# A change to a kernel

A Trainium2 kernel in raw Bass. Each change is traced through the code before it is run; then its result is given, and at the end why.

## The inputs

From the reference program:

~~~python
D_MODEL = 1024
BATCH = 1
SEQ = 512
DEPTH = 2
N_MIXERS = 2
N_HYENA = (DEPTH + 1) // 2
N_RWKV = DEPTH // 2
RMS_EPS = 1e-6
HY_ORDER = 2
HY_N_PROJ = HY_ORDER + 1
HY_SHORT_CONV = 3
HY_EMB = 33
HY_BANDS = (HY_EMB - 1) // 2
HY_FILTER_WIDTH = 64
HY_DECAY_TARGET = 1e-2
HY_FAST_DECAY_PCT = 0.3
HY_SLOW_DECAY_PCT = 1.5
RW_HEAD = 64
RW_HEADS = D_MODEL // RW_HEAD
RW_DECAY_LORA = 64
RW_ICLR_LORA = 64
RW_VRES_LORA = 32
RW_GATE_LORA = 128
RW_GN_EPS = RW_HEAD * 1e-5
RW_N_LERP = 6
D_FF = ((8 * D_MODEL // 3 + 255) // 256) * 256
FFN_CONV = 3
_first_inputs = first_inputs
_narrow_inputs = first_inputs
DEPTH_2 = 1
MLA_HEADS = 4
QK_NOPE_DIM = 64
QK_ROPE_DIM = 32
V_HEAD_DIM = 64
Q_RANK = D_MODEL // 4
KV_RANK = D_MODEL // 8
ROPE_BASE = 10000.0
Q_BLOCK = 128
SG_GROUPS = 4
SG_WIDTH = D_MODEL // 4
SG_CHUNK = 128
CONV_WIDTH = D_MODEL // 4
CONV_K = 3
POOL_WINDOWS = (2, 4, 8, 16)
POOL_WIDTH = D_MODEL // 4
POOL_GROUP = POOL_WIDTH // 4
N_BRANCH = 4
EPS = 1e-6
N_MOD = 6
def setup_inputs(seed=0):
    out = dict(first_inputs(seed))
    for name, value in second_inputs(seed + 1).items():
        if name != "x":
            out[name + "_2"] = value
    for name, value in third_inputs(seed + 2).items():
        if name != "x":
            out[name + "_3"] = value
    return out
def setup_inputs(seed=0):
    import zlib
    import numpy as np
    out = dict(_drawn_inputs(seed))
    spreads = {}
    factors = {'gate_b_2': 3.44,
     'b_dw_3': 5.614,
     'g_conv_ln_3': 3.853,
     'b_conv_ln_3': 3.636,
     'g_out_attn_3': 3.644,
     'g_out_conv_3': 3.742,
     'g_norm2_3': 2.696}
    for name, (base, spread) in spreads.items():
        noise = np.random.default_rng([zlib.crc32(name.encode()), seed]).standard_normal(out[name].shape)
        drawn = base * np.exp(spread * noise) if base else spread * noise
        out[name] = jnp.asarray(drawn.astype(out[name].dtype))
    for name, factor in factors.items():
        out[name] = (out[name] * factor).astype(out[name].dtype)
    return out
~~~

## The kernel

This version passes the check below. Parts that the changes do not touch are left out, as marked.

~~~python
from contextlib import ExitStack, nullcontext
import numpy as np
import concourse.bass as bass
from concourse import mybir
F32 = mybir.dt.float32
F32R = mybir.dt.float32r
I32 = mybir.dt.int32
ACT = mybir.ActivationFunctionType
ALU = mybir.AluOpType
AX = mybir.AxisListType
P = 128
S = 512
D = 1024
DT = D // P
# ... lines 15 to 50 left out
POFF, NPAR = {}, 0
# ... lines 52 to 93 left out
class Steps:
    def __init__(self, eng, sem):
        self.eng, self.sem, self.n = eng, sem, 0
    def go(self, ins):
        ins.then_inc(self.sem, 1)
        self.n += 1
    def carry(self):
        self.eng.sem_inc(self.sem, 1)
# ... lines 102 to 108 left out
    def tell(self, *sems):
        self.settle()
        for s in sems:
            self.eng.sem_inc(s, 1)
# ... lines 113 to 119 left out
        self.st, self.j, self.it, self.body = st, j, it, body
# ... lines 121 to 144 left out
def build(nc, d, out):
    ctx = ExitStack()
    with ctx:
        sems = {}
        def sem(name):
            if name not in sems:
                sems[name] = ctx.enter_context(nc.semaphore(name))
            return sems[name]
# ... lines 153 to 174 left out
        arena = sb("arena", [P, NT, S])
# ... lines 176 to 178 left out
        X = sb("X", [P, DT, S])
        with nc.sbuf_tensor("h_low", [P, DT, S], F32R) as h_low:
            pass
        H = sb("H", [P, DT, S])
        root = sb("root", [P, S])
        par = sb("par", [P, NPAR])
        cst = sb("cst", [P, NCST])
        gp = ctx.enter_context(nc.psum_tensor("gp", [P, BANKS, S], F32))
        aux = ctx.enter_context(nc.psum_tensor("aux", [P, BANKS, S], F32))
        def pcol(name, i=0):
            return par[:, bass.ds(POFF[name] + i, 1)]
# ... lines 190 to 197 left out
        x_ready = sem("x_ready")
# ... lines 199 to 201 left out
        sum_ready, stat_ready = sem("sum_ready"), sem("stat_ready")
        sq_ready, sq_folded = sem("sq_ready"), sem("sq_folded")
# ... lines 204 to 207 left out
        def slab_wait(pe, slab, it=None, per_it=0):
# ... lines 209 to 230 left out
        def split_act(act, slab, st, it=None, per_it=0):
# ... lines 232 to 262 left out
        def split_pe(pe, name, high, low, ksizes=None, before=None, body=8, beside=None, between=None, opening=0):
# ... lines 264 to 269 left out
            def passes(t, s, i, k):
# ... lines 271 to 273 left out
                for q, (wt, x) in enumerate(((w_high, high), (w_high, low), (w_low, high))):
# ... lines 275 to 289 left out
            for t in loop_tiles(pe, st, None, body):
# ... lines 291 to 296 left out
                for s, n in enumerate(kt):
# ... lines 298 to 307 left out
        def high_act(act, a, high, shift=None, keep=False):
            for k in range(DT):
                n_act.h += 1
                act.wait_ge(h_made, n_act.h)
                bias = None if shift is None else pcol("b_ada3", shift * DT + k)
                if keep:
                    a(nc.scalar.activation(H[:, k, :], H[:, k, :], ACT.Identity, bias=bias))
                if bias is None or keep:
                    nc.scalar.activation(high(k), H[:, k, :], ACT.Copy).then_inc(h_high, 1)
                else:
                    nc.scalar.activation(high(k), H[:, k, :], ACT.Identity, bias=bias).then_inc(h_high, 1)
        def split_h_dve(dve, v, high, low, make, shift=None):
            def lower(k):
                dve.wait_ge(h_high, n_dve.high + k + 1)
                if shift is None:
                    nc.vector.tensor_tensor(low(k), H[:, k, :], high(k).bitcast(F32), ALU.subtract).then_inc(h_ready, 1)
                else:
                    nc.vector.scalar_tensor_tensor(out=low(k), in0=H[:, k, :], scalar=pcol("b_ada3", shift * DT + k),
# ... lines 326 to 335 left out
        def split_norm_dve(dve, v, gain, parts, g0=0):
            n_dve.sums += 1
            n_dve.sq += DT
            dve.wait_ge(stat_ready, n_dve.sums)
            split_h_dve(dve, v, tiles_of(parts), tiles_of(parts, DT), lambda k: nc.vector.scalar_tensor_tensor(
                out=H[:, k, :], in0=X[:, k, :], scalar=pcol(gain, g0 + k), in1=root[:], op0=ALU.mult, op1=ALU.mult))
        def split_gain_act(k, gain, g0, high):
            nc.scalar.activation(high(k), X[:, k, :], ACT.Copy, scale=pcol(gain, g0 + k))
        def split_gain_dve(k, gain, g0, high, low):
            nc.vector.scalar_tensor_tensor(out=low(k), in0=X[:, k, :], scalar=pcol(gain, g0 + k),
                                           in1=high(k).bitcast(F32), op0=ALU.mult, op1=ALU.subtract).then_inc(h_ready, 1)
        def residual_gain_act(act, a, name, gain, g0, high, sq):
            base = n_act.x - DT
            def made(k):
                act.wait_ge(x_ready, base + k + 1)
                split_gain_act(k, gain, g0, high)
                nc.scalar.activation(sq(k), X[:, k, :], ACT.Square).then_inc(sq_ready, 1)
            n_act.x += DT
# ... lines 354 to 358 left out
        def residual_gain_dve(dve, v, name, bias, gain, g0, high, low, sq):
            def made(k):
                dve.wait_ge(sq_ready, n_dve.sq + k + 1)
                split_gain_dve(k, gain, g0, high, low)
                if k:
                    fold_dve(v, sq, k)
            for t in loop_tiles(dve, STAGE[name], v):
                consume_wait(dve, t)
                x = X[:, t.j, :]
                v.go(nc.vector.tensor_tensor(x, gp[:, t.bank, :], x, ALU.add) if bias is None else
                     nc.vector.scalar_tensor_tensor(out=x, in0=gp[:, t.bank, :], scalar=bias(t.j), in1=x,
                                                    op0=ALU.add, op1=ALU.add))
                v.tell(drained[t.bank], x_ready)
# ... lines 372 to 377 left out
        def inverse_root(act, a, scale, eps, bank=0, into=None):
            dst = root[:] if into is None else into
            n_act.sums += 1
            nc.scalar.preload_act_table_set("natural_log_exp_and_others")
            act.wait_ge(sum_ready, n_act.sums)
            a(nc.scalar.activation(dst, aux[:, bank, :], ACT.Ln, scale=scale, bias=const(eps) if eps else 0.0))
            nc.scalar.activation(dst, dst, ACT.Exp, scale=-0.5).then_inc(stat_ready, 1)
        def root_act(act, a):
            inverse_root(act, a, 1.0 / D, "eps")
        def root_dve(dve, v):
            n_dve.sums += 1
            n_dve.sq += DT
            dve.wait_ge(stat_ready, n_dve.sums)
# ... lines 391 to 394 left out
        def split_tile_dve(dve, v, src, high, low, done):
            v(nc.vector.tensor_copy(high, src))
            v.go(nc.vector.tensor_tensor(low, src, high, ALU.subtract))
# ... lines 398 to 403 left out
                eng.wait_ge(shared_done, st.shared0 + t.j + 1)
            else:
                eng.wait_ge(slab_done, st.slab0 + st.slabs)
        def shared_tile_done(t, last):
            if t.j < t.st.tiles - 1:
# ... lines 409 to 418 stand in the diff
                split_ahead_act(act, t)
            square(DT - 1)
        def norm_act(act, a, n, src, sq, src_wait, scale, eps="eps", root_wait=None, first=None):
            for k in range(n):
                if first and k == DT - 2:
                    split_first_act(act, first)
                src_wait(k)
                nc.scalar.activation(sq(k), src(k), ACT.Square).then_inc(sq_ready, 1)
            if root_wait:
                root_wait()
            inverse_root(act, a, scale, eps)
        def norm_pe(pe, n, sq):
            if n_pe.sums:
                pe.wait_ge(stat_ready, n_pe.sums)
            for k in range(n):
                n_pe.sq += 1
                pe.wait_ge(sq_ready, n_pe.sq)
                last = nc.tensor.matmul(aux[:, 0, :], ones, sq(k), start=(k == 0), stop=(k == n - 1))
            last.then_inc(sum_ready, 1)
            n_pe.sums += 1
        def folded_norm_pe(pe, sq, apart=True, added=None):
            if n_pe.sums:
                pe.wait_ge(stat_ready, n_pe.sums)
# ... lines 442 to 446 left out
            if apart:
                nc.tensor.matmul(aux[:, 0, :], ones, sq(DT - 2), start=added is None, stop=False)
                pe.wait_ge(sq_ready, n_pe.sq)
            nc.tensor.matmul(aux[:, 0, :], ones, sq(DT - 1), start=not apart, stop=True).then_inc(sum_ready, 1)
            n_pe.sums += 1
# ... lines 452 to 456 left out
        def folds_dve(dve, v, sq, n=DT - 1):
            for k in range(1, n):
                dve.wait_ge(sq_ready, n_dve.sq + k + 1)
                fold_dve(v, sq, k)
            v.tell(sq_folded)
        def norm_dve(dve, v, n, src, gain, dst, done):
            n_dve.sums += 1
            n_dve.sq += n
            dve.wait_ge(stat_ready, n_dve.sums)
            for k in range(n):
                nc.vector.scalar_tensor_tensor(out=dst(k), in0=src(k), scalar=gain(k), in1=root[:],
                                               op0=ALU.mult, op1=ALU.mult).then_inc(done, 1)
        n_pe, n_act, n_dve = Count(), Count(), Count()
        Xk, Hk = (lambda k: X[:, k, :]), (lambda k: H[:, k, :])
        def arena_tiles(base):
            return lambda k: arena[:, base + k, :]
        def x_wait(eng, count):
            base = count.x - DT
            def wait(k):
                if base >= 0:
                    eng.wait_ge(x_ready, base + k + 1)
# ... lines 478 to 480 left out
        def pre_norm_act(act, a, first=None):
            norm_act(act, a, DT, Xk, Hk, x_wait(act, n_act), 1.0 / D, first=first)
            n_act.x += DT
        def root_norm_act(act, a):
            norm_act(act, a, 0, None, None, None, 1.0 / D)
            n_act.x += DT
        def pre_norm_dve(dve, v, gain, g0=0):
            norm_dve(dve, v, DT, Xk, lambda k: pcol(gain, g0 + k), Hk, h_ready)
# ... lines 489 to 496 left out
        def residual_dve(dve, v, name, bias=None, body=8, sq=None, beside=None):
            st = STAGE[name]
            for t in loop_tiles(dve, st, v, body):
                consume_wait(dve, t)
                if bias is None:
                    ins = nc.vector.tensor_tensor(X[:, t.idx, :], gp[:, t.bank, :], X[:, t.idx, :], ALU.add)
                else:
                    ins = nc.vector.scalar_tensor_tensor(out=X[:, t.idx, :], in0=gp[:, t.bank, :],
                                                         scalar=bias(t.idx), in1=X[:, t.idx, :],
                                                         op0=ALU.add, op1=ALU.add)
                v.go(ins)
                v.tell(drained[t.bank], x_ready)
# ... lines 509 to 513 left out
        def copy_act(act, a, name, dst, func=ACT.Copy, bias=None, rows=P, done=None, body=8):
            st = STAGE[name]
            for t in loop_tiles(act, st, a, body):
# ... lines 517 to 519 left out
                kw = {} if bias is None else {"bias": bias(t.idx)}
# ... lines 521 to 563 left out
        def hyena_pe(pe):
            split_x = h_parts_before(pe)
            def beside(j):
                if j == 2:
                    pe.wait_ge(cst_in, 16)
                    folded_norm_pe(pe, arena_tiles(hX1), False)
# ... lines 570 to 604 left out
            pe.wait_ge(stat_ready, 1)
# ... lines 606 to 660 left out
        def hyena_act(act, a):
# ... lines 662 to 669 left out
            for k in range(DT):
                nc.scalar.activation(arena[:, hX1 + k, :], X[:, k, :], ACT.Square).then_inc(sq_ready, 1)
            n_act.x += DT
            split_first_act(act, "hy_in", 2)
            for t in loop_tiles(act, STAGE["hy_in"], a, body=24):
# ... lines 675 to 696 left out
                nc.scalar.activation(arena[:, hX1 + t.idx, :], z, ACT.Identity, scale=pcol("hy_conv_w", 24 + t.idx),
                                     bias=pcol("hy_conv_b", t.idx)).then_inc(hy_copied, 1)
# ... lines 699 to 847 left out
        ADA_GROUP = 4
        def ada_load(sp, i, it=None, per_it=0):
            if i >= 2:
                sp.wait_ge(ada_used, i - 1 if it is None else it * per_it + (i - 1))
            src = d["ada"][i] if it is None else d["ada"][i:][it * per_it]
            sp.dma_start(ADA_W[i % 2], src).then_inc(ada_in[i % 2], 16)
        def ada_dve(dve, v, i, it=None):
# ... lines 855 to 859 left out
            if i % ADA_GROUP == ADA_GROUP - 1:
                first = i - (ADA_GROUP - 1)
                sums = par[:, POFF["mod_sums3"]:POFF["mod_sums3"] + ADA_GROUP]
# ... lines 863 to 879 left out
        def ffn1_act(act, a, layer):
# ... lines 881 to 885 left out
            for t in loop_tiles(act, STAGE[f"up{layer}"], a):
                tmp, z = arena[:, ffT + t.j % 4, :], gp[:, t.bank, :]
                split_ahead_act(act, t)
                if t.it is None and t.j == 0:
                    root_act(act, a)
                    if layer:
                        act.wait_ge(ada_c, 16)
                        act.wait_ge(stat_ready, n_act.sums)
# ... lines 894 to 899 left out
                nc.scalar.activation(tmp, z, ACT.Identity, scale=ff_cols(layer, t, 1),
                                     bias=pcol("ff_conv_b", layer * 2 * F1T + t.idx)).then_inc(aff_ready, 1)
# ... lines 902 to 908 left out
            else:
                squares_beside_act(act, a, f"down{layer}", Xk, arena_tiles(ffX2), x_wait(act, n_act))
        def ffn1_dve(dve, v, layer):
            if layer == 0:
                dve.sem_inc(pair_done, 2)
# ... lines 914 to 1046 left out
        def rwkv_pe(pe):
# ... lines 1048 to 1050 left out
            for n, (w, out, slabs) in enumerate(((side[0], tiles[0], 0), (MU_W, tiles[1], 1), (side[1], tiles[2], 1),
# ... lines 1052 to 1056 left out
                for k in range(DT):
                    if n == 0 and k == 2:
                        folded_norm_pe(pe, arena_tiles(ffX2))
                    if n == 0:
                        pe.wait_ge(x_ready, DT + k + 1)
                    last = nc.tensor.matmul(dst, w[:, k, :], X[:, k, :], start=(k == 0), stop=(k == DT - 1))
                last.then_inc(lora_psum, 1)
                if slabs:
                    pe.wait_ge(lora_psum, F3 + n + 1)
                    pe.sem_inc(slab_done, slabs)
# ... lines 1067 to 1097 left out
            for name in ("rw_a2", "rw_w2"):
# ... lines 1099 to 1101 left out
                for t in loop_tiles(pe, st):
# ... lines 1103 to 1105 left out
                    src = arena[:, wTA, :] if name == "rw_a2" else root[half, :]
# ... lines 1107 to 1329 left out
        def rwkv_act(act, a):
# ... lines 1331 to 1358 left out
            for dst, src, func in ((root[:], RAW_W, ACT.Tanh), (RAW_G, RAW_G, ACT.Sigmoid)):
                nc.scalar.activation(dst, src, func).then_inc(lora_ready, 1)
# ... lines 1361 to 1384 left out
            def decays(nxt, d):
# ... lines 1386 to 1389 left out
                nc.scalar.activation(EX[d], EX[d], ACT.Exp, scale=-KAPPA).then_inc(rw_exp, 1)
# ... lines 1391 to 1427 left out
            def rates(p):
                if p == 2:
                    act.wait_ge(raw_copied, RAW)
                for x, bias in ((arena[:, wA + p, :], pcol("rw_a0", p)), (arena[:, wS + p, :], pcol("rw_w0", p)),
                                (arena[:, wS + DT + p, :], pcol("rw_w0", DT + p))):
                    nc.scalar.activation(x, x, ACT.Sigmoid, bias=bias).then_inc(rkv_ready, 1)
# ... lines 1434 to 1452 left out
            def deviations(i):
                act.wait_ge(rw_var, i + 1)
                nc.scalar.activation(NORMS[:, 32 * i:32 * i + 32], aux[:, 2 + i, 32 * i:32 * i + 32], ACT.Sqrt,
                                     scale=1.0 / HD, bias=const("gn_eps")).then_inc(rw_root2, 1)
# ... lines 1457 to 1469 left out
        def rwkv_pool(pool, g):
            cols = lambda name, at_, n: par[:, POFF[name] + at_:POFF[name] + at_ + DT].unsqueeze(2).broadcast_to((P, DT, n))
            gain = lambda n: cols("norm_mix", DT, n)
# ... lines 1473 to 1530 left out
        def rwkv_dve(dve, v):
# ... lines 1532 to 1742 left out
            def free(t):
                dve.wait_ge(yg_ready, t.j + 1)
                dve.sem_inc(drained[t.bank], 1)
# ... lines 1746 to 1784 left out
        def final_gain_act(act, a):
            base = n_act.x - DT
            def made(k):
                act.wait_ge(x_ready, base + k + 1)
                split_gain_act(k, "norm_mix_pre2", 0, tiles_of(bH))
                nc.scalar.activation(sq_x(k), X[:, k, :], ACT.Square).then_inc(sq_ready, 1)
                nc.scalar.activation(sq_g(k), X[:, k, :], ACT.Square, scale=pcol("final_norm", k)).then_inc(sq_ready, 1)
# ... lines 1792 to 1799 left out
        def final_gain_dve(dve, v, beside):
            def made(k):
                dve.wait_ge(sq_ready, n_dve.sq + 2 * k + 2)
# ... lines 1803 to 1806 left out
            for t in loop_tiles(dve, STAGE["down1"], v):
# ... lines 1808 to 1810 left out
                v.tell(drained[t.bank], x_ready)
# ... lines 1812 to 1825 left out
        def final_roots_act(act, a):
# ... lines 1827 to 1829 left out
            nc.scalar.activation(INV_1, LN_1, ACT.Exp, scale=-1.0).then_inc(final_ln, 1)
            nc.scalar.activation(ROOT_1, LN_1, ACT.Exp, scale=-0.5).then_inc(final_ln, 1)
            act.wait_ge(final_scaled, PAST + 2)
            nc.scalar.activation(LN_2, INV_1, ACT.Ln, scale=1.0 / D, bias=const("eps")).then_inc(final_ln, 1)
            act.wait_ge(final_scaled, PAST + 3)
            nc.scalar.activation(COMB, LN_2, ACT.Exp, scale=-0.5).then_inc(final_ln, 1)
# ... lines 1836 to 1844 left out
        def final_norm_dve(dve, v, lo, hi):
            for k in range(lo, hi):
                nc.vector.scalar_tensor_tensor(out=X[:, k, :], in0=X[:, k, :], scalar=pcol("final_norm", k), in1=ROOT_1,
                                               op0=ALU.mult, op1=ALU.mult).then_inc(x_ready, 1)
# ... lines 1849 to 1854 left out
        def sum_pe(pe, n, src):
            pe.wait_ge(stat_ready, n_pe.sums)
            for k in range(n):
                last = nc.tensor.matmul(aux[:, 0, :], ones, src(k), start=(k == 0), stop=(k == n - 1))
            last.then_inc(sum_ready, 1)
            n_pe.sums += 1
        def mean_act(act, width):
            n_act.sums += 1
            act.wait_ge(sum_ready, n_act.sums)
            nc.scalar.activation(root[:], aux[:, 0, :], ACT.Copy, scale=1.0 / width).then_inc(stat_ready, 1)
        def centre_dve(dve, v, n, src):
            n_dve.sums += 1
            dve.wait_ge(stat_ready, n_dve.sums)
# ... lines 1868 to 1870 left out
        def scale_shift_dve(dve, v, n, src, gain, bias, dst, done):
            n_dve.sums += 1
            n_dve.sq += n
            dve.wait_ge(stat_ready, n_dve.sums)
            for k in range(n):
                v(nc.vector.scalar_tensor_tensor(out=dst(k), in0=src(k), scalar=gain(k), in1=root[:],
                                                 op0=ALU.mult, op1=ALU.mult))
                nc.vector.tensor_scalar(dst(k), dst(k), bias(k), None, ALU.add).then_inc(done, 1)
# ... lines 1879 to 1949 left out
        def attention_dve(dve, v, A, beside=None):
            def maximum(i):
# ... lines 1952 to 1956 left out
                else:
                    nc.vector.tensor_scalar(stat(n, 1), stat(n, 0), u.root, -1.0, ALU.mult, ALU.mult).then_inc(at_max, 1)
# ... lines 1959 to 1970 left out
        relu_ready, f_ready, o_sum = sem("relu_ready"), sem("f_ready"), sem("o_sum")
# ... lines 1972 to 2039 left out
        def two_pool(pool, g):
# ... lines 2041 to 2046 left out
            def add(b, k):
                pool.wait_ge(merged, (1 + (b == 0)) * DT + k + 1)
                pool.wait_ge(weighed, SCANNED + (b == 0) * DT + k + 1)
                nc.gpsimd.tensor_tensor(H[:, k, :], H[:, k, :], arena[:, bG + b * DT + k, :], ALU.add).then_inc(merged, 1)
# ... lines 2051 to 2057 left out
        def two_pe(pe):
            def beside(j):
                if j == 2:
                    final_sums_pe(pe)
                if j == 6:
                    norm_pe(pe, 2, bsq)
                if j == 8:
                    norm_pe(pe, 1, arena_tiles(bOUT + 2))
                if j == 10:
                    pe.wait_ge(in2_ready, 8)
                    sum_pe(pe, 2, arena_tiles(bV))
                if j == 13:
                    norm_pe(pe, 2, arena_tiles(bOUT + 3))
# ... lines 2071 to 2079 left out
            def branch_tile(b, t, bank):
                made, st = (mla_out, sg_out, conv_out, pool_out)[b], STAGE[f"br2_{b}"]
                high, at_high, at_low = BRANCH[b]
                for k in range(2):
# ... lines 2084 to 2087 left out
                    for q, (wt, x) in enumerate(((w_high, high[:, at_high + k, :]), (w_high, br_low[:, at_low + k, :]),
# ... lines 2089 to 2136 left out
            pe.wait_ge(stat_ready, n_pe.sums)
# ... lines 2138 to 2161 left out
            folded_norm_pe(pe, arena_tiles(8))
            constants_pe(5)
            ffn2_pe(pe, 2, lambda j: folded_norm_pe(pe, arena_tiles(8), False) if j == 5 else None)
            folded_norm_pe(pe, arena_tiles(8), added=root[:])
            constants_pe(3)
        def post_norm_act(act, a, name, ready):
            for t in loop_tiles(act, STAGE[name], a):
# ... lines 2169 to 2172 left out
                nc.scalar.activation(arena[:, 8 + t.j, :], arena[:, t.j, :], ACT.Square).then_inc(sq_ready, 1)
            norm_act(act, a, 0, None, None, None, 1.0 / D)
        def post_gain_act(act, gain):
            base = n_act.x - DT
            for k in range(DT):
                act.wait_ge(x_ready, base + k + 1)
                nc.scalar.activation(fH[:, k, :], X[:, k, :], ACT.Copy, scale=pcol(gain, k)).then_inc(h_high, 1)
                nc.scalar.activation(arena[:, 8 + k, :], X[:, k, :], ACT.Square).then_inc(sq_ready, 1)
            n_act.x += DT
        def mean_error_act(act, a):
            n_act.sums += 1
            act.wait_ge(sum_ready, n_act.sums)
            a(nc.scalar.activation(root[:], aux[:, 0, :], ACT.Square, scale=1.0 / D, bias=const("eps")))
            nc.scalar.activation(root[:], root[:], ACT.Copy, scale=EPS * D / P).then_inc(stat_ready, 1)
        def post_norm_dve(dve, v, gain, after=None):
            n_dve.sums += 1
            n_dve.sq += DT
            dve.wait_ge(stat_ready, n_dve.sums)
            for k in range(DT):
                o = arena[:, k, :]
                v(nc.vector.scalar_tensor_tensor(out=o, in0=o, scalar=pcol(gain, k), in1=root[:],
                                                 op0=ALU.mult, op1=ALU.mult))
                nc.vector.tensor_tensor(X[:, k, :], X[:, k, :], o, ALU.add).then_inc(x_ready, 1)
                if after and k:
                    after(k - 1)
            if after:
                after(DT - 1)
            n_dve.x += DT
        def post_gain_dve(dve, v, gain):
            def lower(k):
                dve.wait_ge(h_high, n_dve.high + k + 1)
                split_gain_dve(k, gain, 0, tiles_of(fH), tiles_of(fH, DT))
            post_norm_dve(dve, v, "norm_mix_post2", lower)
            folds_dve(dve, v, arena_tiles(8), DT)
            n_dve.sums += 1
            n_dve.sq += DT
# ... lines 2209 to 2214 stand in the diff
                if t.j == 0:
                    final_roots_act(act, a)
                act.wait_ge(in2_scaled, PAST + t.j + 1)
                a.go(nc.scalar.activation(arena[:, t.j, :], gp[:, t.bank, :],
                                          ACT.Gelu_apprx_tanh if bU <= t.j < bCX else ACT.Copy))
                a.tell(drained[t.bank], in2_ready)
                if t.j == 2:
                    for k in range(3):
                        nc.scalar.activation(arena[:, bOUT + k, :], arena[:, bCQ + k, :], ACT.Square).then_inc(sq_ready, 1)
                if t.j == 6:
                    inverse_root(act, a, 1.0 / 256, "eps")
                if t.j == 8:
                    act.wait_ge(lat_ready, 2)
                    inverse_root(act, a, 1.0 / 128, "eps")
# ... lines 2229 to 2231 left out
                if t.j == 11:
                    act.wait_ge(ln_c, 1)
                    for k in range(2):
                        nc.scalar.activation(arena[:, bOUT + 3 + k, :], arena[:, bV + k, :], ACT.Square).then_inc(sq_ready, 1)
                if t.j == 13:
                    inverse_root(act, a, 1.0 / 256, "eps")
            def gates(name, first, free):
                for t in loop_tiles(act, STAGE[name], a, body=16):
# ... lines 2240 to 2243 left out
                    a.go(nc.scalar.activation(arena[:, bG + t.j, :], gp[:, t.bank, :], ACT.Sigmoid,
                                              bias=pcol("gate_b2", first + t.j)))
# ... lines 2246 to 2283 left out
            for k in range(DT):
                act.wait_ge(merged, 3 * DT + k + 1)
                nc.scalar.activation(bH[:, k, :], H[:, k, :], ACT.Copy).then_inc(out_high, 1)
            split_first_act(act, "out2", 2, 3)
            post_norm_act(act, a, "out2", o_ready)
            post_gain_act(act, "norm_ffn_pre2")
# ... lines 2290 to 2297 stand in the diff
                v(nc.vector.tensor_copy(ang, POS[RP].bitcast(I32)))
                v(nc.vector.tensor_scalar(ang, ang, const("invf")[RP], None, ALU.mult))
                v(nc.vector.tensor_copy(s, ang))
            elif step == 1:
                reduce_angle(v, nc.vector, s, t)
# ... lines 2303 to 2311 left out
        def two_dve(dve, v):
            def latent(n, base, gain):
                norm_dve(dve, v, n, arena_tiles(base), lambda k: pcol(gain, k), arena_tiles(base), lat_ready)
            for t in loop_tiles(dve, STAGE["in2"], v, body=16):
# ... lines 2316 to 2324 left out
                if t.j == 11:
                    centre_dve(dve, v, 2, arena_tiles(bV))
                if t.j == 14:
                    scale_shift_dve(dve, v, 2, arena_tiles(bV), lambda k: pcol("sg_ln_g2", k), lambda k: pcol("sg_ln_b2", k),
                                    arena_tiles(bV), ln_ready)
# ... lines 2330 to 2346 left out
            def pool_level(i, lv):
                x, lag = arena[:, bP + i, :], 1 << lv
                src = arena[:, bOUT + 2 + (lv - 1) % 2, :] if lv else x
                dst = arena[:, bOUT + 2 + lv % 2, :]
                v.go(nc.vector.tensor_copy(dst[:, 0:lag], src[:, 0:lag]))
                v(nc.vector.tensor_tensor(dst[:, lag:S], src[:, lag:S], src[:, 0:S - lag], ALU.add))
# ... lines 2353 to 2371 left out
            def gated(b):
                for t in loop_tiles(dve, STAGE[f"br2_{b}"]):
                    g, m = arena[:, bG + (b % 2) * DT + t.j, :], H[:, t.j, :]
# ... lines 2375 to 2378 left out
                    else:
                        v(nc.vector.tensor_tensor(g, gp[:, t.bank, :], g, ALU.mult))
                        dve.sem_inc(drained[t.bank], 1)
# ... lines 2382 to 2427 left out
            def out_low(k):
                dve.wait_ge(out_high, SCANNED + k + 1)
                nc.vector.tensor_tensor(bH[:, DT + k, :], H[:, k, :], bH[:, k, :].bitcast(F32),
# ... lines 2431 to 2440 left out
            folds_dve(dve, v, arena_tiles(8))
            dve.sem_inc(f_ready, 2)
# ... lines 2443 to 2445 left out
            for t in loop_tiles(dve, STAGE["ff2b_2"], v):
                o = arena[:, t.idx, :]
                dve.wait_ge(o_ready, DT + t.j + 1)
                consume_wait(dve, t)
                v.go(nc.vector.tensor_tensor(o, gp[:, t.bank, :], o, ALU.add))
# ... lines 2451 to 2457 stand in the diff
        SELM = lambda qb: arena[:, 34 + qb, 0:(qb + 1) * P]
        SCORE, WORK = arena[:, 38, :], arena[:, 40, :]
        REL = lambda n: arena[:, 39 + 2 * (n % 2), :]
        ROOT_AT = arena[:, 39, :]
        IW = arena[:, 45, 0:4 * AH]
# ... lines 2463 to 2484 left out
        in3_at = lambda tile: IN3.index(tile) + 1
# ... lines 2486 to 2503 left out
        pair_stat = lambda i, kind: root[:, 8 * (i % 2) + 2 * kind:8 * (i % 2) + 2 * kind + 2]
# ... lines 2505 to 2526 left out
            return [n for (tile, _), heads in table.items() if tile == j for n in heads]
        TAPS = range(OWN_TAPS, CONVK - 1)
        cv_quad, cv_prod = f_comb, hy_ready
        cv_in, cv_freed = x_in[0:2], lora_ready
        CV_IN0, CV_FREED0 = 16, 3
# ... lines 2532 to 2537 stand in the diff
            split_pool(pool, g, run, AHEAD, 11)
            g(nc.gpsimd.memset(POOL_PAD[:, 0:CONVK - 1], 0.0))
            def product(i, pad):
                pool.wait_ge(in3_ready, in3_at(dCG + i))
                g(nc.gpsimd.tensor_tensor(pad[:, CONVK - 1:], arena[:, dCA + i, :], arena[:, dCG + i, :], ALU.mult))
# ... lines 2543 to 2566 left out
            for i in range(2):
                for q, at_ in enumerate(QUAD_AT[i]):
# ... lines 2569 to 2589 left out
                pool.wait_ge(cv_sq, USED + k + 1)
                g(nc.gpsimd.tensor_tensor(CV_SQ(k), CV_SQ(k), CV_SQ(k - 1), ALU.add))
            g.tell(cv_folded)
            pool.wait_ge(cv_stat, USED + 2)
            for k in range(4):
# ... lines 2595 to 2601 stand in the diff
                    g, w = k % 4, POFF["iw3"] + k * AH
                    last = nc.tensor.matmul(aux[g * GROUP:(g + 1) * GROUP, 1, :], par[:, w:w + GROUP], H[:, k, :],
                                            start=(k < 4), stop=(k >= 4), skip_group_check=True)
                last.then_inc(iw_psum, 1)
            def index_weights_turned():
# ... lines 2607 to 2613 left out
            pe.wait_ge(stat_ready, n_pe.sums)
# ... lines 2615 to 2624 left out
            def index(heads):
                for n in heads:
                    qb, h = n // AH + 1, n % AH
                    if n == 0:
                        pe.wait_ge(ro_ready, 5)
                    if n == 2 * AH:
                        pe.wait_ge(ro_ready, len(ROTATED))
                    if n >= 3:
                        pe.wait_ge(ix_relu, n - 2)
                    nc.tensor.matmul(ix_bank(n)[:, 0:(qb + 1) * P], arena[half(h), dIQ + h // 2, qb * P:(qb + 1) * P],
                                     arena[half(h), dIK, 0:(qb + 1) * P], start=True, stop=True).then_inc(ix_psum, 1)
            def head_sums_of(i):
                n_pe.sq += 1
                pe.wait_ge(sq_ready, n_pe.sq)
# ... lines 2639 to 2662 left out
            def beside_in3b(j, k):
                if (j, k) in IN3B_TURN:
                    turn(IN3B_TURN[j, k])
                if (j, k) in IN3B_INDEX:
                    index(IN3B_INDEX[j, k])
# ... lines 2668 to 2672 left out
            for t in loop_tiles(pe, st):
                bank_wait(pe, t)
                for k in range(DT):
# ... lines 2676 to 2682 left out
                    if (t.j, k) in V3_INDEX:
                        index(V3_INDEX[t.j, k])
                    last = nc.tensor.matmul(gp[:, t.bank, :], H[:, k, t.j * P:(t.j + 1) * P],
# ... lines 2686 to 2692 left out
            def channel_sum(n, src):
                pe.wait_ge(cv_folded, USED + n + 1)
                nc.tensor.matmul(aux[:, 3, :], ones, src, start=True, stop=True).then_inc(cv_sum, 1)
# ... lines 2696 to 2722 left out
            folded_norm_pe(pe, Hk)
# ... lines 2724 to 2782 left out
        def out3_pe(pe, channel_sum):
# ... lines 2784 to 2801 left out
            for t in tiles[0:RING]:
                products(t, range(4, DT)).then_inc(slab_done, 1)
            for t in tiles[RING:]:
                bank_wait(pe, t)
                slab_wait(pe, st.slab0 + t.j)
# ... lines 2807 to 2813 stand in the diff
                    w = (n // AH + 2) * P
                    act.wait_ge(ix_psum, n + 1)
                    if n >= 2:
                        act.wait_ge(ix_used, n - 1)
                    nc.scalar.activation(REL(n)[:, 0:w], ix_bank(n)[:, 0:w], ACT.Relu).then_inc(ix_relu, 1)
            def keep(t, tile):
                dst, src = arena[:, tile, :], gp[:, t.bank, :]
                if dQ <= tile < dV:
                    i = tile - dQ
                    a.go(nc.scalar.activation(dst, src, ACT.Copy, scale=pcol("g_q3" if i < 4 else "g_k3")))
                    if i >= 2:
                        act.wait_ge(hd_sq, i - 1)
                    a.go(nc.scalar.activation(hsq(i), src, ACT.Square))
                    a.tell(drained[t.bank], in3_ready, sq_ready)
                else:
                    a.go(nc.scalar.activation(dst, src, ACT.Sigmoid if dCG <= tile < dIQ else ACT.Copy))
                    a.tell(drained[t.bank], in3_ready)
            round_masks_act(a, mask3)
            nc.scalar.preload_act_table_set("sigmoid_and_others")
# ... lines 2833 to 2852 left out
            for t in loop_tiles(act, STAGE["in3b"]):
                relus(relus_of(IN3B_INDEX, t.j))
                if t.j == 11:
                    act.wait_ge(hd_sq, 2 * AH // 2)
                    nc.scalar.activation(HST, aux[:, 0, 0:4 * 2 * AH], ACT.Sqrt, scale=1.0 / HD,
                                         bias=const("eps")).then_inc(hd_root, 1)
# ... lines 2859 to 2882 left out
            def root_of(dst, src):
                a(nc.scalar.activation(dst, src, ACT.Ln, scale=1.0 / 512, bias=const("eps")))
                return nc.scalar.activation(dst, dst, ACT.Exp, scale=-0.5)
# ... lines 2886 to 2891 left out
            def square(k, done):
                nc.scalar.activation(CV_SQ(k), arena[:, dCV + k, :], ACT.Square).then_inc(done, 1)
            def beside(i):
                if i == 0:
                    taps(20, len(TAPS))
                if i in (2, 6):
                    act.wait_ge(cv_prod, i // 4 + 1)
                    a.go(nc.scalar.activation(arena[:, dCV + 2 + i // 4, :], aux[:, 3, :], ACT.Identity,
                                              bias=pcol("b_dw3", 2 + i // 4)))
# ... lines 2901 to 2914 left out
            nc.scalar.preload_act_table_set("natural_log_exp_and_others")
# ... lines 2916 to 2918 left out
            for k in range(4):
                act.wait_ge(cl_ready, k + 1)
                a(nc.scalar.activation(arena[:, dCV + k, :], arena[:, dCV + k, :], ACT.Silu, scale=pcol("g_conv_ln3", k),
                                       bias=pcol("b_conv_ln3", k)))
                square(k, cv_silu)
            nc.scalar.preload_act_table_set("natural_log_exp_and_others")
            channel_root(2)
            pre_norm_act(act, a, "ff1a_3")
# ... lines 2927 to 2930 left out
        def pairs_act(act, beside):
            def exp(i):
# ... lines 2933 to 2935 left out
                for h in range(2):
                    nc.scalar.activation(arena[:, chances(i) + h, 0:nk_of(i)], gp[:, 2 * (i % 2) + h, 0:nk_of(i)], ACT.Exp,
                                         bias=pair_stat(i, 1)[:, h:h + 1], scale=head_root(i, 1, h),
# ... lines 2939 to 2957 left out
        def pairs_dve(dve, v, beside):
            def maximum(i):
                dve.wait_ge(at_score, PAIR0 + i + 1)
                v(nc.vector.tensor_reduce(pair_stat(i, 0), gp[:, score_banks(i), 0:nk_of(i)], AX.X, ALU.max))
# ... lines 2962 to 2974 left out
        def modulated_norm_dve(dve, v, gain, high, low, shift=None):
            n_dve.sums += 1
            n_dve.sq += DT
            dve.wait_ge(stat_ready, n_dve.sums)
            split_h_dve(dve, v, high, low, lambda k: nc.vector.scalar_tensor_tensor(
                out=H[:, k, :], in0=X[:, k, :], scalar=pcol(gain, k), in1=root[:], op0=ALU.mult, op1=ALU.mult), shift)
        def gated_residual_dve(dve, v, name, gate, body=8, sq=None):
            for t in loop_tiles(dve, STAGE[name], v, body):
# ... lines 2983 to 2986 left out
                v.tell(drained[t.bank], x_ready)
# ... lines 2988 to 2990 left out
        def three_dve(dve, v):
# ... lines 2992 to 3017 left out
            def scores(qb):
                sc = SCORE[:, 0:(qb + 1) * P]
                for h in range(AH):
# ... lines 3021 to 3028 left out
                    dve.sem_inc(ix_used, 1)
# ... lines 3030 to 3128 left out
        def store(sp):
            for k in range(DT):
                sp.wait_ge(x_ready, DT * (X_UPDATES - 1) + k + 1)
                sp.dma_start(out[k], X[:, k, :]).then_inc(out_stored, 16)
# ... lines 3133 to 3182 left out
        def _(sp):
            w = d["weights"]
            sp.dma_start(par[:], d["par"]).then_inc(par_in, 16)
            for k in range(DT // 2):
                sp.dma_start(X[:, 2 * k:2 * k + 2, :], d["x"][:, 2 * k:2 * k + 2, :]).then_inc(x_in[k], 16)
# ... lines 3188 to 3444 left out
~~~

## The check

Each version is built for the chip and then run in the instruction-level simulator with its race detector on. The run must end, and the outputs must be finite and agree with the reference within bounds. A version can fail by a data race, a semaphore race, a deadlock, NaN or inf, wrong values, a read of memory that it has not written, or a refusal by the build. The simulator fills memory that was never written with NaN and refuses most reads of bytes that still belong to an earlier tile.

## Change 1, to the kernel above

~~~diff
--- before.py
+++ after.py
@@ -409,10 +409,12 @@
                 last.then_inc(shared_done, 1)
         def at(base, t, per):
             return base + per * t.j if t.it is None else t.it * (per * t.body) + (base + per * t.j)
-        def squares_beside_act(act, a, name, src, sq, src_wait):
+        def squares_beside_act(act, a, name, src, sq, src_wait, gained=None):
             def square(k):
                 src_wait(k)
                 nc.scalar.activation(sq(k), src(k), ACT.Square).then_inc(sq_ready, 1)
+                if gained:
+                    gained(k)
             for t in loop_tiles(act, STAGE[name], a):
                 if t.j:
                     square(t.j - 1)
@@ -2209,6 +2211,49 @@
             n_dve.high += DT
             n_dve.h += DT
         o_ready = sem("o_ready")
+        o_root, x_pooled = sem("o_root"), sem("x_pooled")
+        O_POOL, O_ADDED, O_DVE = (0, 1), 2, tuple(range(3, DT))
+        O_ORDER = (3, 4, 0, 5, 6, 1, 7, 2)
+        O_ROOT = aux[:, 1, :]
+        def shared_root_act(act, a):
+            n_act.sums += 1
+            nc.scalar.preload_act_table_set("natural_log_exp_and_others")
+            act.wait_ge(sum_ready, n_act.sums)
+            a(nc.scalar.activation(root[:], aux[:, 0, :], ACT.Ln, scale=1.0 / D, bias=0.0))
+            nc.scalar.activation(O_ROOT, root[:], ACT.Exp, scale=-0.5).then_inc(stat_ready, 1)
+            nc.scalar.activation(root[:], root[:], ACT.Exp, scale=-0.5).then_inc(o_root, 1)
+        def shared_update_pool(pool, g):
+            pool.wait_ge(o_root, 1)
+            for k in O_POOL:
+                o = arena[:, k, :]
+                g(nc.gpsimd.tensor_tensor(o, o, root[:], ALU.mult))
+                nc.gpsimd.tensor_tensor(X[:, k, :], X[:, k, :], o, ALU.add).then_inc(x_pooled, 1)
+            o = arena[:, O_ADDED, :]
+            nc.gpsimd.tensor_tensor(o, o, root[:], ALU.mult).then_inc(x_pooled, 1)
+        def shared_update_dve(dve, v, gain):
+            n_dve.sums += 1
+            n_dve.sq += DT
+            dve.wait_ge(stat_ready, n_dve.sums)
+            for i, k in enumerate(O_DVE):
+                o = gp[:, i % 2, :]
+                v(nc.vector.scalar_tensor_tensor(out=o, in0=arena[:, k, :], scalar=pcol(gain, k), in1=O_ROOT,
+                                                 op0=ALU.mult, op1=ALU.mult))
+                nc.vector.tensor_tensor(X[:, k, :], X[:, k, :], o, ALU.add).then_inc(x_ready, 1)
+            dve.wait_ge(x_pooled, len(O_POOL) + 1)
+            nc.vector.tensor_tensor(X[:, O_ADDED, :], X[:, O_ADDED, :], arena[:, O_ADDED, :], ALU.add).then_inc(x_ready, 1)
+            dve.sem_inc(x_ready, len(O_POOL))
+            n_dve.x += DT
+        def shared_squares_act(act, a):
+            mine = n_act.x - DT
+            for k in O_ORDER:
+                if k in O_POOL:
+                    act.wait_ge(x_pooled, O_POOL.index(k) + 1)
+                else:
+                    mine += 1
+                    act.wait_ge(x_ready, mine)
+                nc.scalar.activation(H[:, k, :], X[:, k, :], ACT.Square).then_inc(sq_ready, 1)
+            inverse_root(act, a, 1.0 / D, "eps")
+            n_act.x += DT
         def two_act(act, a):
             for t in loop_tiles(act, STAGE["in2"], a, body=16):
                 split_ahead_act(act, t)
@@ -2290,8 +2335,10 @@
             ffn2_relu_act(act, a, 2, 0, 16, lambda j: mean_error_act(act, a) if j == 7 else None)
             copy_act(act, a, "ff2a_2", arena_tiles(0), done=o_ready)
             ffn2_relu_act(act, a, 2, 1)
-            squares_beside_act(act, a, "ff2b_2", arena_tiles(0), arena_tiles(8), lambda k: act.wait_ge(o_sum, k + 1))
-            inverse_root(act, a, 1.0 / D, None)
+            squares_beside_act(act, a, "ff2b_2", arena_tiles(0), arena_tiles(8), lambda k: act.wait_ge(o_sum, k + 1),
+                               gained=lambda k: k in O_POOL + (O_ADDED,) and a.go(nc.scalar.activation(
+                                   arena[:, k, :], arena[:, k, :], ACT.Copy, scale=pcol("norm_ffn_post2", k))))
+            shared_root_act(act, a)
         def trig_dve(v, step):
             ang, s, c, t = ANG[RP], SIN[RP], COS[RP], TMP[RP]
             if step == 0:
@@ -2451,7 +2498,7 @@
                 v.tell(drained[t.bank], o_sum)
                 if t.j == DT - 2:
                     folds_dve(dve, v, arena_tiles(8))
-            post_norm_dve(dve, v, "norm_ffn_post2")
+            shared_update_dve(dve, v, "norm_ffn_post2")
         trig_done = sem("trig_done")
         dCA, dCG, dIQ, dIK, dQ, dK, dV, dAT, dCV = 0, 4, 8, 12, 13, 17, 21, 25, 29
         ROTC, ROTS = arena[:, 33, :], arena[:, 34, :]
@@ -2532,6 +2579,7 @@
         def three_pool(pool, g):
             run = ("in3a", "in3b")
             split_pool(pool, g, run, 0, AHEAD)
+            shared_update_pool(pool, g)
             pool.wait_ge(x_ready, 7 * DT)
             pool.dma_start(ROTC, d["rotc"]).then_inc(rot_in, 16)
             pool.dma_start(ROTS, d["rots"]).then_inc(rot_in, 16)
@@ -2595,7 +2643,7 @@
                 nc.gpsimd.tensor_tensor(arena[:, dCV + k, :], arena[:, dCV + k, :], CV_ROOT, ALU.mult).then_inc(cl_ready, 1)
             ffn2_pool(pool, g, 3)
         def three_pe(pe):
-            norm_pe(pe, DT, Hk)
+            norm_pe(pe, DT, lambda i: Hk(O_ORDER[i]))
             constants_pe(5)
             def index_weights():
                 for k in range(DT):
@@ -2807,7 +2855,7 @@
                 products(t, range(DT)).then_inc(slab_done, 1)
         def three_act(act, a):
             assert n_act.x == 7 * DT
-            pre_norm_act(act, a)
+            shared_squares_act(act, a)
             high_act(act, a, tiles_of(H3_high), 0, True)
             def relus(heads):
                 for n in heads:
~~~

### Trace

1. Hunks in order.
   - `squares_beside_act` gains `gained`, called after each square; it touches `sq_ready` and arena tiles.
   - A block adds `o_root`, `x_pooled`, `O_ROOT = aux[:, 1, :]`, and the functions `shared_root_act`, `shared_update_pool`, `shared_update_dve` and `shared_squares_act`.
   - `two_act` scales tiles 0, 1, 2 by `norm_ffn_post2` on ScalarE and calls `shared_root_act`.
   - `two_dve` ends with `shared_update_dve`, using `gp` banks 0 and 1.
   - `three_pool` calls `shared_update_pool` after its first `split_pool`.
   - `three_pe` sums squares in `O_ORDER`.
   - `three_act` makes squares with `shared_squares_act`.

2. The gained tiles. For k = 0, ScalarE waits `o_sum` 1, squares `arena[:, 0, :]` into `arena[:, 8, :]`, then rewrites `arena[:, 0, :]` with Copy and a scale. Could the Copy clobber the square's source? Both are on ScalarE, and the square is issued first, with no wait between the two. The visible folds read arena 8 upward. DVE's tiles 3 to 7 stay unscaled and get the gain from `scalar=pcol(gain, k)`; tiles 0, 1, 2 get it exactly once, on ScalarE. The arithmetic is the same product.

3. Does Pool see the scaled tiles? The Copies go through `a.go`, which increments ScalarE's step semaphore. In `shared_root_act` the Ln is issued through `a(...)`, the form used everywhere else when the next line reads the result, and the first Exp does read `root`. If that form settles at the step count `n`, the earlier Copies are included in it. The second Exp then increments `o_root`, and Pool does `pool.wait_ge(o_root, 1)`. That chain covers tiles 0, 1, 2 and `root`. The body of `Steps.__call__` is left out.

4. The root in two places. Ln writes `root`; Exp reads it into `O_ROOT`, incrementing `stat_ready`; Exp then rewrites `root` in place. Could DVE read `root` half written? DVE reads only `O_ROOT`, and Pool waits for the later `o_root`. PE's earlier use, `added=root[:]`, belongs to the sum whose `sum_ready` ScalarE waits for. With `bias=0.0` the Ln matches the old `inverse_root(..., None)`.

5. PSUM. `O_ROOT` is aux bank 1, written by ScalarE, then read by DVE after `stat_ready`. The visible PE writer of that bank is `index_weights`, which multiplies `H[:, k, :]`; H for that use follows the next norm, hence all of DVE's update. Where `constants_pe(3)` and `constants_pe(5)` write is left out, so a collision there cannot be settled. The DVE scratch `gp[:, i % 2, :]` runs i = 0..4 in banks 0, 1, 0, 1, 0, after DVE itself consumed all `ff2b_2` tiles. The next PE products need the new norm's parts. For each i, each DVE instruction has one PSUM tensor input: `O_ROOT` with an SBUF arena tile, then `o` with an SBUF X tile. Writes are fp32. Pool touches only SBUF, as the PSUM page of the Trainium skill requires of GpSimd.

6. Bank reuse by DVE: at i = 2 the multiply rewrites bank 0, which the add of i = 0 read. Same engine, in order, read before write, with the settled multiply of i = 1 between; the add of i itself reads a value settled by `v(...)`. This holds.

7. Pool. For k = 0 and 1: `g(...)` multiplies and settles, then the add increments `x_pooled` to 1 and 2. The third multiply takes it to 3. DVE's `dve.wait_ge(x_pooled, len(O_POOL) + 1)` waits for 3, then adds tile 2. Nothing else is printed incrementing `x_pooled`. Pool comes after `split_pool(..., 0, AHEAD)`, whose body is left out; no printed line makes it depend on this update, so no cycle shows.

8. Counts on `x_ready`. `assert n_act.x == 7 * DT` gives 56, so `mine` starts at 48. `O_ORDER` is (3, 4, 0, 5, 6, 1, 7, 2). ScalarE's waits are: tile 3 at 49, tile 4 at 50, tile 0 at `x_pooled` 1, tile 5 at 51, tile 6 at 52, tile 1 at `x_pooled` 2, tile 7 at 53, tile 2 at 54. DVE increments for 3, 4, 5, 6, 7 (49 to 53), then for tile 2 (54), then `dve.sem_inc(x_ready, len(O_POOL))` adds 2, to 56. The totals agree, and `pool.wait_ge(x_ready, 7 * DT)` is met. PE takes `Hk(O_ORDER[i])` at the i-th `sq_ready`, the order in which ScalarE wrote them.

9. Is the bump of 2 held behind tile 2's add? The lines are `nc.vector.tensor_tensor(X[:, O_ADDED, :], ...).then_inc(x_ready, 1)` and then `dve.sem_inc(x_ready, len(O_POOL))`. The add is not issued through `v(...)`, and no `settle` or wait stands between. The PSUM page of the Trainium skill states that a semaphore op is a sequencer instruction, that it waits only for earlier engine instructions to be dispatched, and that its increment can fire while they are in flight. The file's own `tell` calls `self.settle()` before `sem_inc`, the ordering absent here.

10. Following it with numbers. The DVE sequencer passes `x_pooled` 3, dispatches tile 2's add, and performs the bump at once. With tile 7 complete, `x_ready` is 53 and becomes 55 while the add still runs. ScalarE, at `act.wait_ge(x_ready, 54)` for tile 2, goes on and squares `X[:, 2, :]` under DVE's write. If tile 7's add is also in flight, 52 becomes 54 and the waits at 53 and 54 both pass early. So the wait for 54 can be met by either of two unordered increments. Does `x_pooled` save it? That wait orders only Pool's work before the add, not the add before the bump.

11. The remaining places. ScalarE rewrites `root` in its next `inverse_root` after `sum_ready`, which needs all squares. In a correct count, tile 2's add follows `x_pooled` 3, so Pool is done with `root`. H as square destination has the same role as in `pre_norm_act`.

12. Weighing. Values, counts, operands and Pool's chain hold on the printed lines. The fault met first is the unsettled bump on `x_ready`: the wait for 54 accepts two different increments, and a race on `X[:, 2, :]` follows from it. The doubt is whether the checker orders a sequencer increment behind the same engine's work, and where `constants_pe` writes. The forecast is a semaphore race.

Verdict before the run: it fails with a semaphore race (chance of passing: 35 in 100).

### Result

The version failed with a semaphore race.

~~~text
SemaphoreRace: Activation (I-18878) waits for semaphore $110 x_ready >= 53, which can be met by DVE (I-24114) (incremented it to 53) and also by DVE (I-24117) (incremented it to 56): on hardware the wait may pass after either.
~~~

## Trying a fix

Step 9 found it. I-24117 is the bump `dve.sem_inc(x_ready, len(O_POOL))`, to 56. Unsettled, it can also meet ScalarE's wait for 53, which counts I-24114, tile 7's add. DVE must see all 54 counted increments before bumping; waiting on `x_ready` itself proves both adds.

~~~diff
--- before.py
+++ after.py
@@ -2242,4 +2242,5 @@
             dve.wait_ge(x_pooled, len(O_POOL) + 1)
             nc.vector.tensor_tensor(X[:, O_ADDED, :], X[:, O_ADDED, :], arena[:, O_ADDED, :], ALU.add).then_inc(x_ready, 1)
+            dve.wait_ge(x_ready, 7 * DT - len(O_POOL))
             dve.sem_inc(x_ready, len(O_POOL))
             n_dve.x += DT
~~~

The new wait is for 56 - 2 = 54, which needs the increments of tiles 3 to 7 and tile 2. The bump is then ordered after every increment that ScalarE's waits for 49 to 54 count, and Pool still reaches 56. None of the six adds depends on the bump, so the wait closes no cycle. The remaining risk is a hidden collision on `aux` bank 1, since the body of `constants_pe` is left out. Chance of passing: 82 in 100.

The patched version passed the check.

The run confirms that with DVE held until `x_ready` is 54, the bump no longer meets a wait meant for an add; the patched version was not run on a chip. The patch cures the fault and keeps the whole change. It gives up only DVE running on past its last adds before the bump. The pass shows no collision on `aux` bank 1 in the simulator, though the left-out `constants_pe` stays unread. The printed lines show no other place to mend.

## Why change 1 failed

The rule is the PSUM page's, from the Trainium skill: a sequencer instruction waits only for earlier engine instructions to be dispatched, so its increment can precede their completion.

Before the change, `post_norm_dve` raised `x_ready` only through `.then_inc` on its adds.

By the page's rule a chip could also square `X[:, 7, :]` or `X[:, 2, :]` before its update; not run.

The trace in hindsight. The forecast was right. Step 9 decided it, and step 10 gave the arithmetic that reaches the wait for 53 as well as the one for 54. Step 12 ranked the wait for 54 first, while the message names 53. The result settles the doubt whether the checker orders a sequencer increment behind the same engine's work: it does not. Step 3 rested on the left-out body of `Steps.__call__`, step 7 on that of `split_pool`, and step 5 on the left-out `constants_pe`; the patched version's pass raises no fault there in the simulator.

To carry over. When a change adds a bare `sem_inc` to a semaphore that other increments also raise, take each wait on it that does not count the bump. The bump is safe there if it is ordered after that wait, or after the increments that the wait counts. Dispatching a compute instruction before the bump on the same engine is not such an order; test each waited value against the bump landing early.
